# A change to a kernel

A Trainium2 kernel in raw Bass. Each change is traced through the code before it is run; then its result is given, and at the end why.

## The inputs

From the reference program:

~~~python
D_MODEL = 1024
BATCH = 1
SEQ = 256
DEPTH = 1
GRID_W = 64
CTX_LEN = 256
N_HEADS = 16
Q_RANK = 256
KV_RANK = 128
NOPE_DIM = 64
ROPE_DIM = 32
V_DIM = 64
ROPE_THETA = 10000.0
Q_BLOCK = 128
ATTN_SCALE = (NOPE_DIM + ROPE_DIM) ** -0.5
CONV_CH = D_MODEL
CONV_WIDTH = 31
CONV_HALF = CONV_WIDTH // 2
P_HEADS = 8
N_KEYS = 128
N_EXPERTS = N_KEYS * N_KEYS
P_DK = 256
P_TOPK = 16
P_CHUNK = 128
EPS = 1e-6
OFF_Q = 0
OFF_KV = Q_RANK
OFF_CONV = Q_RANK + KV_RANK + ROPE_DIM
OFF_GATE = OFF_CONV + 2 * CONV_CH
N_IN = OFF_GATE + 2 * D_MODEL
CHUNK = 64
QBLOCK = 128
SB_HEADS = 8
SB_HEAD_DIM = 64
SB_WIDTH = SB_HEADS * SB_HEAD_DIM
HG_HEADS = 8
HG_KDIM = 64
HG_VDIM = 64
HG_WIDTH = HG_HEADS * HG_KDIM
HG_VWIDTH = HG_HEADS * HG_VDIM
N_BRANCHES = 2
N_GROUPS = 4
EXPERTS_PER_GROUP = 4
N_EXPERTS_2 = N_GROUPS * EXPERTS_PER_GROUP
TOP_K_INNER = 2
D_EXPERT = 512
IN_COLS = 3 * SB_WIDTH + 2 * HG_WIDTH + 2 * HG_VWIDTH + N_BRANCHES * D_MODEL
_drawn_inputs = setup_inputs
def setup_inputs(seed=0):
    out = dict(first_inputs(seed))
    for name, value in second_inputs(seed + 1).items():
        if name != "x":
            out[name + "_2"] = value
    return out
def setup_inputs(seed=0):
    import zlib
    import numpy as np
    out = dict(_drawn_inputs(seed))
    spreads = {}
    factors = {'q_norm_g': 8.0,
     'kv_norm_g': 3.707,
     'conv_b': 2.738,
     'conv_ln_g': 2.699,
     'conv_ln_b': 5.574,
     'ln1_g_2': 3.234,
     'hg_norm_g_2': 15.208,
     'hg_lb_logits_2': 6.24,
     'b_router_expert_2': 59.312,
     'final_g_2': 7.487,
     'ln2_g_2': 8.0,
     'b_router_group_2': 8.0}
    for name, (base, spread) in spreads.items():
        noise = np.random.default_rng([zlib.crc32(name.encode()), seed]).standard_normal(out[name].shape)
        drawn = base * np.exp(spread * noise) if base else spread * noise
        out[name] = __import__('jax').numpy.asarray(drawn.astype(out[name].dtype))
    for name, factor in factors.items():
        out[name] = (out[name] * factor).astype(out[name].dtype)
    return out
~~~

## The kernel

This version passes the check below. Parts that the changes do not touch are left out, as marked.

~~~python
from contextlib import ExitStack
import numpy as np
import concourse.bass as bass
from concourse import mybir
F32 = mybir.dt.float32
F32R = mybir.dt.float32r
I32 = mybir.dt.int32
U32 = mybir.dt.uint32
ALU = mybir.AluOpType
ACT = mybir.ActivationFunctionType
AX = mybir.AxisListType
P = 128
D = 1024
T = 256
TT = T // P
K = D // P
EPS = 1e-6
SLOT = 4096
RING = 3
# ... lines 20 to 22 left out
ATTN_SCALE = (NOPE + ROPE) ** -0.5
TAPS = 31
HALF = TAPS // 2
# ... lines 26 to 32 stand in the diff
AT_OUT = AT_O + SPLIT_O
AT_PQ = AT_OUT + SPLIT_OUT
SPLITS = AT_PQ + SPLIT_PQ
SPLIT2 = [p for p in range(16) if p // 2 != 2]
ROWS = [(0, 1, 16), (1, 4, 8), (4, 8, 4), (8, 16, 2)]
EARLY = TOPU + MID
MAIN = NKEYS - EARLY
PRE = EARLY // 2
DVE_B = 5
MID_LOADS = [16 * (MID // 6)] * 3 + [0]
# ... lines 43 to 60 left out
for _name, _n in (("mod1", 4), ("first", 2), ("w_in", 1), ("rest", 14), ("w_uq", 1), ("w_ukv", 1),
                  ("w_pw", 2), ("w_o", 2), ("w_out", 2), ("w_pq", 4), ("keys", 1), ("early_u", TOPU // 4),
                  ("w_in2", 9), ("branch2", 2), ("w_out2", 1), ("moe", 48)):
    STREAM[_name] = BLOCKS
# ... lines 65 to 71 stand in the diff
    n_units = HEADS * TT
    order, done = [("S", 0), ("S", 1)], 0
    for n in range(n_units):
        if n + 2 < n_units:
            order.append(("S", n + 2))
        conv = [("C", i) for i in range(done, conv_steps(n))]
        done = conv_steps(n)
# ... lines 79 to 111 left out
def tile_plan():
    readers, first = [], {}
    def add(name, n, reader):
        first[name] = len(readers)
# ... lines 116 to 125 left out
    at = {}
# ... lines 127 to 151 left out
def build(nc, w, out):
    readers, TILE, ATT = tile_plan()
    order = attention_order()
    with ExitStack() as ctx:
        def sb(name, shape, dt=F32):
            return ctx.enter_context(nc.sbuf_tensor(name, shape, dt))
        def sem(name):
            return ctx.enter_context(nc.semaphore(name))
# ... lines 160 to 163 left out
        def rounded(*places):
            out, at = [], 0
            with ExitStack() as under:
                for name, start, *shape in places:
                    if start > at:
                        under.enter_context(nc.sbuf_tensor(name + "_before", [P, start - at], F32))
# ... lines 170 to 172 left out
        ring, ring_r = zip(*(sb_both(f"ring{i}", [P, SLOT]) for i in range(RING)))
        xh, xh_r = sb_both("xh", [P, 2, K, T])
        work, work_r = sb_both("work", [P, 2048])
        xT = xh[:, 0]
        hT = xh[:, 1]
# ... lines 178 to 188 left out
        top_lo, top_hi2 = rounded(("top_lo", TOPU * T + 18432, K, T), ("top_hi2", TOPU * T + 20480, D))
# ... lines 190 to 193 left out
        pick = sb("pick", [P, 3, T])
# ... lines 195 to 202 left out
        psD_all = ctx.enter_context(nc.psum_tensor("psD", [P, 2048], F32))
        psD = [psD_all[:, 512 * i:512 * (i + 1)] for i in range(4)]
        psY = ctx.enter_context(nc.psum_tensor("psY", [P, 2048], F32))
        ident, ones, iota = cst[:, 0:128], cst[:, 128:256], cst[:, 256:384]
# ... lines 207 to 219 left out
        def wk(at, n, aside=False):
# ... lines 221 to 252 left out
        eqa = psY.rearrange("p (n m) -> p n m", n=PH * TOPK)
        qpT = ar(0, 16, T)
        gate_all = ar(0, NKEYS, T)
        conv_w = pick[:].rearrange("p a t -> p (a t)")[:, 0:K * TAPS]
        xn = ar(14336, K, T)
        csq = ar(12288, K, T)
# ... lines 259 to 264 stand in the diff
            return (hi1_a, hi1_b, hi1_c)[c % 3] if c < SPLIT_IN else top_hi[c % 3]
        def split_at(rings, c):
            idx, f = split_block(c)
            return rings[idx % RING][:, f * D:(f + 1) * D]
        def split2_at(rings, d):
            p = SPLIT2[d // 2]
            f = 2 * (p % 2) + d % 2
            return rings[(STREAM["w_in2"] + 1 + p // 2) % RING][:, f * D:(f + 1) * D]
# ... lines 273 to 289 stand in the diff
        lmask = ar(0, LEVELS, P).bitcast(U32)
        cst2 = ar(896, 3, P)
        tri_lt, tri_gt, blk64 = cst2[:, 0, :], cst2[:, 1, :], cst2[:, 2, :]
# ... lines 293 to 330 left out
        w_loaded = [sem(f"w_loaded{i}") for i in range(RING)]
# ... lines 332 to 354 left out
        split_done, merged_hi_ready, merged_lo_ready = sem("split_done"), sem("merged_hi_ready"), sem("merged_lo_ready")
        x_ready = sem("x_ready")
# ... lines 357 to 363 stand in the diff
        early_done, early_ready, early_gated = sem("early_done"), sem("early_ready"), sem("early_gated")
        mid_used, mid_ready, mid_gated = sem("mid_used"), sem("mid_ready"), sem("mid_gated")
        usum_part = sem("usum_part")
        u_done, usum_ready, gelu_done, v_done = sem("u_done"), sem("usum_ready"), sem("gelu_done"), sem("v_done")
        wgt_ready, wgt_hi_ready, wgt_lo_ready = sem("wgt_ready"), sem("wgt_hi_ready"), sem("wgt_lo_ready")
        u_hi_ready, u_lo_ready, v_hi_ready, v_lo_ready = (
            sem("u_hi_ready"), sem("u_lo_ready"), sem("v_hi_ready"), sem("v_lo_ready"))
        col_loaded = [sem(f"col_loaded{i}") for i in range(4)]
        x_stored, x_back, h_hi_ready, h_split = sem("x_stored"), sem("x_back"), sem("h_hi_ready"), sem("h_split")
# ... lines 373 to 399 left out
        def _(sp):
            def load(idx, src, n=SLOT):
                if idx >= RING:
                    sp.wait_ge(w_used, idx - RING + 1)
                sp.dma_start(ring[idx % RING][:, 0:n], src).then_inc(w_loaded[idx % RING], 16)
# ... lines 405 to 421 left out
            for i in range(4):
                load(STREAM["w_pq"] + i, w["w_pq"][i])
                if i == 1:
                    sp.wait_ge(x_ready, K)
                    sp.dma_start(x_kept, xT.rearrange("p k t -> p (k t)")).then_inc(x_stored, 16)
            load(STREAM["keys"], w["keys"], 2048)
            at = STREAM["early_u"]
            with sp.Fori(0, TOPU // 12) as it:
                for j in range(RING):
                    sp.wait_ge(w_used, it * RING + (at + j - RING + 1))
                    slot = (at + j) % RING
                    sp.dma_start(ring[slot][:], w["early_u"][bass.ds(it * RING + j, 1)]
                                 .rearrange("a p n -> (a p) n")).then_inc(w_loaded[slot], 16)
            for b in range(TOPU // 12 * RING, TOPU // 4):
                load(at + b, w["early_u"][b])
            def unit(u, src):
                sp.dma_start(col_slot[u % 4], src).then_inc(col_loaded[u % 4], 16)
            for m in range(MID // 2):
                if m < 3:
                    sp.wait_ge(w_used, STREAM["w_in2"] - 2 + m // 2)
                else:
# ... lines 443 to 452 stand in the diff
                    sp.wait_ge(v_done, it * 8 + (2 * u - 6))
                    unit(u, w["early_v"][bass.ds(it * 4 + u, 1)].rearrange("a p n -> (a p) n"))
            for u in range(PRE - PRE % 4, PRE + 4):
                sp.wait_ge(v_done, 2 * u - 6)
                unit(u, w["early_v"][u] if u < PRE else w["tables"][u - PRE])
            with sp.Fori(1, MAIN // 4) as it:
                for c in range(4):
                    sp.wait_ge(v_done, it * 4 + (EARLY + c - 3))
                    unit(PRE + c, w["tables"][bass.ds(it * 4 + c, 1)].rearrange("a p n -> (a p) n"))
            sp.wait_ge(v_done, EARLY)
            sp.dma_start(in2_early[0], w["w_in2"][0]).then_inc(out2_loaded, 16)
            sp.dma_start(in2_early[1], w["w_in2"][1]).then_inc(x_stored, 16)
            sp.wait_ge(u_done, MAIN)
            sp.dma_start(xT.rearrange("p k t -> p (k t)"), x_kept).then_inc(x_back, 16)
            sp.wait_ge(v_done, NKEYS)
# ... lines 468 to 504 left out
            for i in (0, 2):
                sp.wait_ge(out_ready, OUT_AT[i + 1])
                sp.dma_start(out[:, OUT_AT[i] * T:OUT_AT[i + 1] * T],
                             hT[:, OUT_AT[i]:OUT_AT[i + 1], :].rearrange("p k t -> p (k t)")).then_inc(stored, 16)
            sp.wait_ge(stored, 64)
        @block.tensor
        def _(pe):
            def use(idx):
                pe.wait_ge(w_loaded[idx % RING], 16 * (idx // RING + 1))
# ... lines 514 to 519 left out
            def group(dst, pairs, frees=0, after=None):
                for i, (a, b) in enumerate(pairs):
                    if after:
                        pe.wait_ge(after[0], after[1] + i + 1)
# ... lines 524 to 692 left out
            def plain(ps, wt, f, src, after, step, frees):
                for k in range(K):
                    if after and k % step == 0:
                        pe.wait_ge(after, k // step + 1)
# ... lines 697 to 747 left out
            def top_u(it, c):
# ... lines 749 to 751 left out
                split(ps, SPLITS + c, it * 12 + (SPLITS + c + 1), h_hi, top_lo, 1 if c % 4 == 0 else 0).then_inc(early_done, 1)
# ... lines 753 to 755 left out
            for c in range(TOPU % 12):
                top_u(TOPU // 12, c)
            pe.wait_ge(early_ready, TOPU // 2 + 2)
# ... lines 759 to 764 left out
                        last.then_inc(w_used, 1)
                last.then_inc(tile_ready, 1)
            pe.wait_ge(pick_ready, 2)
# ... lines 768 to 784 stand in the diff
                pe.wait_ge(gate_copied, n + 1)
                pe.wait_ge(early_gated, n + 1)
                pe.wait_ge(a_ready, n + 1)
                pe.wait_ge(b_same, n + 1)
                for i in range(8):
                    if i == DVE_B:
                        pe.wait_ge(b_ready, n + 1)
                    at = (8 * (n % 2) + i) * P
                    last = nc.tensor.matmul(psD_all[:, at:at + P], one_a[:, n % 2, i, :], one_b[:, n % 2, i, :],
# ... lines 794 to 800 stand in the diff
                                     start=(k == 0), stop=(k == K - 1), skip_group_check=True)
                    last = nc.tensor.matmul(bank[:, 0:T], lo[:, k * P:(k + 1) * P], h_hi[:, k, :],
                                            start=False, stop=(k == K - 1), skip_group_check=True)
                last.then_inc(u_done, 1)
            def expert_v(nth, b, v_lo, first=False, last_column=False):
                pe.wait_ge(wgt_lo_ready, nth + 1)
                pe.wait_ge(v_lo_ready, nth + 1)
                for t in range(TT):
                    for i, (wgt, v) in enumerate(((wgt_hi, v_hi[b]), (wgt_hi, v_lo), (wgt_lo, v_hi[b]))):
                        for h in range(2):
                            last = nc.tensor.matmul(psY[:, t * D + h * 512:t * D + (h + 1) * 512],
                                                    wgt[:, b, t * P:(t + 1) * P], v[:, h * 512:(h + 1) * 512],
                                                    start=first and i == 0, stop=False, skip_group_check=True)
                    if last_column and t == 0:
                        last.then_inc(y_turned, 1)
                last.then_inc(v_done, 1)
            def early_v(nth, e, first=False):
# ... lines 818 to 824 stand in the diff
                for e in range(8):
                    early_v(it * 8 + e, e)
            for e in range(PRE // 4 * 8, EARLY):
                early_v(e, e)
            pe.wait_ge(h_split, 3 * K)
            expert_u(0, 0)
            with pe.Fori(0, MAIN // 4 - 1) as it:
# ... lines 832 to 834 left out
            for c in range(4):
                if c < 3:
                    expert_u(MAIN - 4 + c + 1, c + 1)
                main_v(MAIN - 4 + c, c, c == 3)
            pe.wait_ge(usum_ready, MAIN)
# ... lines 840 to 846 left out
            for m in range(4):
                if m % 2 == 0:
                    pe.wait_ge((out2_loaded, x_stored)[m // 2], 16 * (1 + m // 2))
# ... lines 850 to 853 left out
            def by_token(n, wt, t, frees):
                ps = tile(n)
                group(ps[:, :], [(hT[:, k, t * P:(t + 1) * P], wt[:, k * 512:(k + 1) * 512]) for k in range(K)],
                      frees).then_inc(tile_ready, 1)
            def second_pair(i, n):
# ... lines 859 to 865 stand in the diff
                                         h2_lo if n < 6 else h2_lo_last, (1 - n % 2) * (1 - j))
                last.then_inc(tile_ready, 1)
# ... lines 868 to 975 left out
            group(ps[0:20, 0:T], [(w_router[:, k, :], hT[:, k, :]) for k in range(K)],
                  after=(h_part, 2 * K)).then_inc(tile_ready, 1)
# ... lines 978 to 1002 left out
            def gate_up(bank, t, side, slot):
                for k in range(K):
# ... lines 1005 to 1008 left out
                    for lo in (0, 64):
                        col = 32 * lo + (k % 4) * 512
# ... lines 1011 to 1110 left out
        def _(act):
            step = [0]
            def seq(ins):
                step[0] += 1
                ins.then_inc(act_step, 1)
                act.wait_ge(act_step, step[0])
            def fn(dst, src, f, **kw):
                return nc.scalar.activation(dst, src, f, **kw)
# ... lines 1119 to 1212 left out
            for m in range(8):
                ps = take(TILE[f"k{m}"])
                fn(kT[0:NOPE, 2 * m, :], ps[0:NOPE, :], ACT.Copy)
                fn(kT[0:NOPE, 2 * m + 1, :], ps[NOPE:2 * NOPE, :], ACT.Copy).then_inc(tile_free["act"], 1)
                ps = take(TILE[f"v{m}"])
                fn(V[:, m // 2, (m % 2) * 512:(m % 2 + 1) * 512], ps[:, :], ACT.Copy).then_inc(tile_free["act"], 1)
# ... lines 1219 to 1230 left out
            def turned(n):
# ... lines 1232 to 1235 left out
                fn(PT[:, h % 4, :, t * P:(t + 1) * P], aux(2 + n % 2).rearrange("p (j q) -> p j q", j=4),
                   ACT.Copy).then_inc(pt_copied, 1)
# ... lines 1238 to 1252 left out
            for c in range(3, SPLIT_O + SPLIT_OUT):
                if c in (5, 7, 9, 11):
                    m = (c - 5) // 2
                    act.wait_ge(merged_ready, m + 1)
                    fn(flat(merged_hi[:, 2 * m:2 * m + 2, :]), flat(merged[:, 2 * m:2 * m + 2, :]),
                       ACT.Copy).then_inc(merged_hi_ready, 1)
# ... lines 1259 to 1263 left out
            act.wait_ge(x_stored, 16)
            for k in range(K):
                act.wait_ge(h_part, k + 1)
                fn(h_hi[:, k, :], hT[:, k, :], ACT.Copy).then_inc(h_hi_ready, 1)
            weight_round(AT_PQ + 2)
            for m in range(8):
# ... lines 1270 to 1273 left out
                fn(flat(qpT[:, 2 * m:2 * m + 2, :]), ps[:, :], ACT.Copy).then_inc(tile_free["act"], 1)
            for n in range(8):
                t, g = divmod(n, 4)
                ps = take(TILE["scores"] + n)
                fn(sc[:, t, 4 * g:4 * g + 4, :].rearrange("p a b -> p (a b)"), ps[:, :],
                   ACT.Copy).then_inc(tile_free["act"], 1)
# ... lines 1280 to 1285 stand in the diff
                act.wait_ge(early_done, 2 * n + 2)
# ... lines 1287 to 1292 stand in the diff
                    g = chosen[:, 2, t * P:(t + 1) * P]
                    fn(g, g, ACT.Exp).then_inc(gexp_ready, 1)
            by_tok = gate_all.rearrange("p e t -> p t e")
            act.wait_ge(pick_ready, 2)
            act.sem_inc(gate_copied, 2)
            def one_hot(it, h):
                b = one_b[:, h, DVE_B:]
                act.wait_ge(b_diff, it * 2 + (h + 1))
# ... lines 1301 to 1333 stand in the diff
                    act.wait_ge(col_loaded[e // 2 % 4], turn * 16 + (16 + MID_LOADS[e // 2 % 4]))
                act.wait_ge(v_done, nth - 1)
                fn(v_hi[e % 2], early_half(col_slot, e), ACT.Copy).then_inc(v_hi_ready, 1)
            def u_next(it, c):
# ... lines 1338 to 1340 left out
                act.wait_ge(col_loaded[unit % 4], it * 16 + (16 * (unit // 4 + 1) + MID_LOADS[unit % 4]))
                fn(u_hi[c % 2], col_slot[unit % 4][:, 0:D], ACT.Copy).then_inc(u_hi_ready, 1)
            def v_next(it, c):
                act.wait_ge(v_done, it * 4 + (EARLY + c - 1))
                fn(v_hi[c % 2], col_slot[(PRE + c) % 4][:, D:2 * D], ACT.Copy).then_inc(v_hi_ready, 1)
            def expert_gelu(n, c):
                act.wait_ge(u_done, n + 1)
                fn(usum[:, c % 2, :], psD[c % 2][:, T:2 * T], ACT.Copy).then_inc(usum_part, 1)
                act.wait_ge(usum_ready, n + 1)
                fn(gel[:, c % 2, :], usum[:, c % 2, :], ACT.Gelu).then_inc(gelu_done, 1)
# ... lines 1351 to 1372 left out
            for h in range(2):
                fn(yT[:, 0, h * 512:(h + 1) * 512], psY[:, h * 512:(h + 1) * 512], ACT.Copy).then_inc(y_first, 1)
            act.wait_ge(v_done, NKEYS)
            fn(yT[:, 1, 512:D], psY[:, D + 512:2 * D], ACT.Copy).then_inc(y_copied, 1)
# ... lines 1377 to 1388 left out
            for k in range(K):
                act.wait_ge(h_part, K + k + 1)
                fn(h2_hi[:, k, :], hT[:, k, :], ACT.Copy).then_inc(h_hi_ready, 1)
            def round2(d):
                idx = STREAM["w_in2"] + 1 + SPLIT2[d // 2] // 2
                act.wait_ge(w_loaded[idx % RING], 16 * (idx // RING + 1))
                if d >= 3:
                    act.wait_ge(split_done, S2 + d - 2)
                fn(hi2(d), split2_at(ring, d), ACT.Copy).then_inc(u_hi_ready, 1)
# ... lines 1398 to 1403 left out
            for t in range(TT):
                ps = take(TILE["vs"] + t)
                fn(vs[:, t, :], ps[:, :], ACT.Copy).then_inc(tile_free["act"], 1)
# ... lines 1407 to 1475 left out
            fn(logitsT[0:20, :], ps[0:20, 0:T], ACT.Copy).then_inc(tile_free["act"], 1)
            for n in range(4):
                ps = take(TILE["hrow"] + n)
                fn(hrow_hi[:, n // 2, (n % 2) * 512:(n % 2 + 1) * 512], ps[:, :], ACT.Copy).then_inc(hrow_hi_ready, 1)
# ... lines 1480 to 1483 left out
            def seated_out(pair, quarter, count, bank):
                act.wait_ge(seated_done, count)
                fn(flat(seated[pair % 2][:, 2 * quarter:2 * quarter + 2, :]), psD[bank][:, :],
                   ACT.Copy).then_inc(seated_ready, 1)
# ... lines 1488 to 1491 left out
            def turn(it, t, ahead=True):
# ... lines 1493 to 1498 left out
                fn(flat(hidT), psD[2][:, :], ACT.Copy).then_inc(hidT_ready, 1)
                if ahead:
                    seated_out(t // 2 + 1, 2 * (t % 2) + 1, it * 8 + (2 * t + 6), 0)
                for side, bank in ((0, 1), (1, 3)):
                    act.wait_ge(down_done, it * 8 + (2 * t + side + 1))
                    for half in range(2):
                        fn(yrow_hi[64 * side:64 * (side + 1), 512 * half:512 * (half + 1)],
                           psD[bank][64 * half:64 * (half + 1), :], ACT.Copy).then_inc(yrow_hi_ready, 1)
# ... lines 1507 to 1518 left out
            for i in (1, 3):
                act.wait_ge(out_ready, OUT_AT[i + 1])
                act.dma_start(out[:, OUT_AT[i] * T:OUT_AT[i + 1] * T],
                              hT[:, OUT_AT[i]:OUT_AT[i + 1], :].rearrange("p k t -> p (k t)")).then_inc(stored, 16)
        @block.gpsimd
        def _(pool):
# ... lines 1525 to 1534 left out
            for k in range(K):
                pool.wait_ge(h_hi_ready, k + 1)
                nc.gpsimd.tensor_tensor(h1_lo[:, k, :], hT[:, k, :], h1_hi[:, k, :].bitcast(F32),
                                        ALU.subtract).then_inc(h_split, 1)
            for c in range(SPLITS + TOPU):
                if c == SPLIT_IN:
                    pool.wait_ge(u_lo_ready, c)
                    pool.wait_ge(krope_ready, 1)
                    for j in range(2):
                        src = krope[64:96, j * T:(j + 1) * T].rearrange("p (a t) -> p a t", a=1).broadcast_to([32, HEADS, T])
                        nc.gpsimd.tensor_copy(kT[64:96, :, j * T:(j + 1) * T], src).then_inc(kr_spread, 1)
                    pool.wait_ge(kr_spread, 2)
                if c == AT_PQ + 2:
                    for k in range(K):
                        pool.wait_ge(h_hi_ready, K + k + 1)
                        nc.gpsimd.tensor_tensor(top_lo[:, k, :], hT[:, k, :], h_hi[:, k, :].bitcast(F32),
                                                ALU.subtract).then_inc(h_split, 1)
# ... lines 1552 to 1581 stand in the diff
                pool.wait_ge(u_hi_ready, U2 + d + 1)
                nc.gpsimd.tensor_tensor(split2_at(ring_r, d), split2_at(ring, d), hi2(d).bitcast(F32),
                                        ALU.subtract).then_inc(u_lo_ready, 1)
        @block.vector
        def _(dve):
            step = [0]
            def seq(ins):
                step[0] += 1
                ins.then_inc(dve_step, 1)
                dve.wait_ge(dve_step, step[0])
# ... lines 1592 to 1598 left out
            tt, ts, stt = nc.vector.tensor_tensor, nc.vector.tensor_scalar, nc.vector.scalar_tensor_tensor
# ... lines 1600 to 1604 left out
            def inverse(name, dim, n=T):
# ... lines 1606 to 1609 left out
                ts(wk(0, n, aside), aux(i % 2)[:, 0:n], 1.0 / dim, EPS, ALU.mult, ALU.add).then_inc(stat_used, 1)
# ... lines 1611 to 1616 left out
            nc.vector.memset(psY[:, 1024:2048], 0.0).then_inc(y_zero, 1)
# ... lines 1618 to 1628 left out
            for k in range(K):
                ts(hT[:, k, :], xn[:, k, :], gx[:, 0, k:k + 1], mod[:, k, 0:1], ALU.mult, ALU.add).then_inc(h_ready, 1)
# ... lines 1631 to 1743 left out
            def normed(j, dst, gain, done, shift=None):
# ... lines 1745 to 1750 left out
                for k in range(K + 1):
                    if k < K:
                        at.append(mark(stt(dst[:, k, :], xT[:, k, :], gain(k), r, ALU.mult, ALU.mult)))
                    if k:
                        dve.wait_ge(dve_step, at[k - 1])
                        ts(dst[:, k - 1, :], dst[:, k - 1, :], shift(k - 1), None, ALU.add).then_inc(done, 1)
# ... lines 1757 to 1774 left out
            for t in range(TT):
# ... lines 1776 to 1798 left out
                tt(gt, bt, bt[:, :, 0:1].broadcast_to([P, PH, TOPK]), ALU.subtract).then_inc(dmax_ready, 1)
# ... lines 1800 to 1818 left out
                mark(ts(cdec[:, 1, :], cdec[:, 0, :], 7, None, ALU.logical_shift_right))
                seq(ts(cdec[:, 0, :], cdec[:, 0, :], NKEYS - 1, None, ALU.bitwise_and))
                mark(nc.vector.tensor_copy(chosen[:, 0, t * P:(t + 1) * P], cdec[:, 0, :]))
                seq(nc.vector.tensor_copy(cstart, cdec[:, 1, :]))
                seq(tt(cj, cpos, cstart, ALU.subtract))
                seq(tt(eqa, each(iota[:, 0:TOPK]), along(cj), ALU.is_equal))
# ... lines 1825 to 1828 left out
            for t in range(TT):
                ps = take(TILE["trans"] + t)
                nc.vector.tensor_copy(pick[:, :, t * P:(t + 1) * P],
                                      ps[:, 0:3 * P].rearrange("p (a t) -> p a t", a=3)).then_inc(pick_ready, 1)
# ... lines 1833 to 1860 stand in the diff
            def v_rest(nth, b, lo, a):
                dve.wait_ge(v_hi_ready, nth + 1)
                tt(lo, a, v_hi[b].bitcast(F32), ALU.subtract).then_inc(v_lo_ready, 1)
            def main_rest(n, c):
                v_rest(n + EARLY, c % 2, *(x[(PRE + c) % 4][:, D:2 * D] for x in (col_lo, col_slot)))
            def weights_split(nth, b, g):
                nc.vector.tensor_copy(wgt_hi[:, b, :], g).then_inc(wgt_hi_ready, 1)
                dve.wait_ge(wgt_hi_ready, nth + 1)
                tt(wgt_lo[:, b, :], g, wgt_hi[:, b, :].bitcast(F32), ALU.subtract).then_inc(wgt_lo_ready, 1)
            def early_rest(nth, e):
                v_rest(nth, e % 2, early_half(col_lo, e), early_half(col_slot, e))
            def early(nth, e):
                dve.wait_ge(v_done, nth - 1)
                g = gate_all[:, bass.ds(nth, 1), :].rearrange("p a t -> p (a t)")
                weights_split(nth, e % 2, g)
                early_rest(nth, e)
            def column(n, c, gate):
                dve.wait_ge(usum_part, n + 1)
                tt(usum[:, c % 2, :], psD[c % 2][:, 0:T], usum[:, c % 2, :], ALU.add).then_inc(usum_ready, 1)
                dve.wait_ge(gelu_done, n + 1)
                g = gel[:, c % 2, :]
# ... lines 1882 to 1907 stand in the diff
            for e in range(PRE // 4 * 8, EARLY):
                early(e, e)
# ... lines 1910 to 1912 left out
            with dve.Fori(0, MAIN // 4 - 1) as it:
                for c in range(4):
                    column(it * 4 + c, c, gate_all[:, bass.ds(it * 4 + (EARLY + c), 1), :])
                    u_rest(it * 4 + (c + 2), c + 2)
                    main_rest(it * 4 + (c + 1), c + 1)
            for c in range(4):
                n = MAIN - 4 + c
                column(n, c, gate_all[:, EARLY + n:EARLY + n + 1, :])
# ... lines 1921 to 1924 left out
            dve.wait_ge(v_done, NKEYS)
            dve.wait_ge(v_done, MAIN)
            nc.vector.tensor_copy(yT[:, 1, 0:512], psY[:, D:D + 512]).then_inc(y_copied, 1)
            seq(tt(both_g, vcol("final_g", 0, K), vcol("ln1_g", 0, K), ALU.mult))
            dve.wait_ge(x_back, 16)
            for k in range(K + 1):
# ... lines 1931 to 1935 left out
                if k:
                    dve.wait_ge(x_ready, K + k)
                    ts(xg[:, k - 1, :], xT[:, k - 1, :], both_g[:, k - 1:k], None, ALU.mult).then_inc(xg_ready, 1)
# ... lines 1939 to 1954 left out
            for k in range(K):
                stt(hT[:, k, :], xT[:, k, :], both_g[:, k:k + 1], r, ALU.mult, ALU.mult).then_inc(h_part, 1)
# ... lines 1957 to 1974 left out
            def weights(level):
                if level >= 2:
                    dve.wait_ge(el_ready, level - 1)
                if level <= 6:
# ... lines 1979 to 1983 left out
                    tt(d[:, :, 1, :], v[:, :, 1, :], mid, ALU.subtract).then_inc(dl_ready, 1)
# ... lines 1985 to 1989 left out
                else:
                    u, v, d = (x.rearrange("p a (c s) -> p a c s", c=4) for x in (cum, cum_wide, Dl))
                    def end(c):
# ... lines 1993 to 2343 left out
~~~

## The check

Each version is built for the chip and then run in the instruction-level simulator with its race detector on. The run must end, and the outputs must be finite and agree with the reference within bounds. A version can fail by a data race, a semaphore race, a deadlock, NaN or inf, wrong values, a read of memory that it has not written, or a refusal by the build. The simulator fills memory that was never written with NaN and refuses most reads of bytes that still belong to an earlier tile. The race detector takes semaphore waits and drains, with what follows from them, as order. Queue order serves between TensorE's matmuls and transposes, except in the row-tile case below; on another engine it does not order a compute instruction's write after an earlier compute instruction's read, whatever the distance. It also counts as data races, when nothing orders them, two engines on one PSUM bank and 32-partition quadrant, reads included; two matmuls from different row tiles of one tiling mode into one bank and quadrant; and two Pool instructions in which different Q7 cores both read or both write the same 16 partitions, the cores being counted from each operand's start partition. A wait on an engine's compute instruction covers its earlier compute instructions. Most reads of SBUF or PSUM bytes last written under another tensor's name are refused, padding included.

## Change 1, to the kernel above

~~~diff
--- before.py
+++ after.py
@@ -26,7 +26,8 @@
 PH, TOPK, NKEYS = 8, 16, 128
 TOPU = 44
 MID = 24
-LEAD = 12
+LEAD = 24
+PARTS = 3 * D // P
 CANDS = 72
 SPLIT_IN, SPLIT_O, SPLIT_OUT, SPLIT_PQ = 28, 8, 6, 14
 AT_O = SPLIT_IN
@@ -65,7 +66,11 @@
     BLOCKS += _n
 STATS = ["x", "ctx", "q", "kv", "mean", "var", "x1", "x2", "xb", "x3", "x4"]
 def mid_done(n):
-    return LEAD + (MID * K - LEAD) * n // (T // 8) if n else 0
+    return LEAD + (MID * PARTS - LEAD) * n // (T // 8) if n else 0
+def mid_pairs(n):
+    return mid_done(n + 1) // (2 * PARTS)
+def mid_rounded(n):
+    return min(MID, mid_done(n) // PARTS + 3)
 def conv_steps(n):
     return 6 + (K * K - 6) * n // (HEADS * TT - 1)
 def attention_order():
@@ -259,6 +264,8 @@
         one_a = work[:, :].rearrange("p (b t e) -> p b t e", b=2, t=8)
         one_b = ring[(STREAM["w_in2"] + 2) % RING][:, 2048:4096].rearrange("p (b t e) -> p b t e", b=2, t=8)
         iota8 = iota.rearrange("p (a e) -> p a e", a=1).broadcast_to([P, 8, P])
+        def mid_weights(rings, col):
+            return rings[col // 2 % 3][:, (col % 2) * D:(col % 2 + 1) * D]
         h_hi, h_lo = xh_r[:, 0], xh_r[:, 1]
         top_hi = [work_r[:, 0:D], work_r[:, D:2 * D], top_hi2]
         def split_hi(c):
@@ -273,17 +280,18 @@
         def hi2(d):
             return ((hi2_a, hi2_a), (hi2_b, hi2_late_b), (hi2_c, hi2_late_c))[d % 3][int(SPLIT2[d // 2] >= 8)]
         h2_hi, h2_lo_last = work_r[:, :].rearrange("p (k t) -> p k t", k=K), xh_r[:, 1]
-        U2, S2 = SPLITS + TOPU + MAIN, SPLITS + TOPU
+        MID_AT = SPLITS + TOPU
+        U2, S2 = MID_AT + MID + MAIN, MID_AT + MID
         usum = work[:, 0:512].rearrange("p (b t) -> p b t", b=2)
         gel = work[:, 512:1024].rearrange("p (b t) -> p b t", b=2)
         wgt_hi, wgt_lo = (work_r[:, lo:lo + 512].rearrange("p (b t) -> p b t", b=2) for lo in (1024, 1536))
         SPLIT0 = STREAM["w_in2"] % RING
         col_slot, col_lo = ([r[(SPLIT0 + i // 2) % RING][:, (i % 2) * 2 * D:(i % 2 + 1) * 2 * D] for i in range(4)]
                             for r in (ring, ring_r))
-        hi_slot, hi_plain = (r[(SPLIT0 + 2) % RING] for r in (ring_r, ring))
+        hi_slot = ring_r[(SPLIT0 + 2) % RING]
         u_hi, v_hi = ([hi_slot[:, (2 * i + j) * D:(2 * i + j + 1) * D] for j in range(2)] for i in range(2))
-        mid_act = [a.rearrange("p (e t) -> p e t", e=8)
-                   for a in (xh[:, 0].rearrange("p k t -> p (k t)"), hi_plain[:, 0:2048], col_slot[3])]
+        mid_hi = [col_lo[3][:, 0:D], col_lo[3][:, D:2 * D], hi_slot[:, 0:D]]
+        iota_wide = psY[:, 0:P]
         def early_half(slots, e):
             return slots[e // 2 % 4][:, (e % 2) * D:(e % 2 + 1) * D]
         yT = ar(0, TT, D)
@@ -357,7 +365,7 @@
         sc_ready = sem("sc_ready")
         dmax_ready, gexp_ready = sem("dmax_ready"), sem("gexp_ready")
         chosen_ready, pick_ready = sem("chosen_ready"), sem("pick_ready")
-        a_same, a_ready, b_same, b_ready = sem("a_same"), sem("a_ready"), sem("b_same"), sem("b_ready")
+        a_ready, b_same, b_ready = sem("a_ready"), sem("b_same"), sem("b_ready")
         b_diff, b_square = sem("b_diff"), sem("b_square")
         gb_done, gate_copied = sem("gb_done"), sem("gate_copied")
         y_zero = sem("y_zero")
@@ -443,10 +451,7 @@
                     sp.wait_ge(mid_used, m - 2)
                 unit(m % 3, w["mid_u"][m])
             for u in range(4):
-                if u < 3:
-                    sp.wait_ge(mid_used, MID // 2 - 2 + u)
-                else:
-                    sp.wait_ge(mid_gated, 2)
+                sp.wait_ge(mid_used, min(MID // 2 - 2 + u, MID // 2))
                 unit(u, w["early_v"][u])
             with sp.Fori(1, PRE // 4) as it:
                 for u in range(4):
@@ -768,17 +773,29 @@
             pe.sem_inc(early_gated, 2)
             pe.sem_inc(gb_done, 2)
             def mid_step(i):
-                col, k = divmod(i, K)
+                col, part = divmod(i, PARTS)
                 m, j = divmod(col, 2)
-                if j + k == 0:
-                    pe.wait_ge(col_loaded[m % 3], 16 * (m // 3 + 1))
-                    if m >= 2:
-                        pe.wait_ge(mid_ready, m - 1)
-                at = j * D + k * P
-                last = nc.tensor.matmul(psY[:, 1024 + 512 * (m % 2) + j * T:1024 + 512 * (m % 2) + (j + 1) * T],
-                                        col_slot[m % 3][:, at:at + P], hT[:, k, :], start=(k == 0), stop=(k == K - 1))
-                if j == 1 and k == K - 1:
-                    last.then_inc(mid_used, 1)
+                if part == 0:
+                    pe.wait_ge(u_hi_ready, MID_AT + col + 1)
+                    if col == 0:
+                        pe.wait_ge(h_split, 3 * K)
+                    if j == 0 and m >= 2:
+                        pe.wait_ge(mid_gated, m - 1)
+                if part == 2 * K:
+                    pe.wait_ge(u_lo_ready, MID_AT + col + 1)
+                ps = psY[:, 1024 + 512 * (m % 2) + j * T:1024 + 512 * (m % 2) + (j + 1) * T]
+                if part < 2 * K:
+                    k, which = divmod(part, 2)
+                    nc.tensor.matmul(ps, mid_hi[col % 3][:, k * P:(k + 1) * P], (h_hi, h_lo)[which][:, k, :],
+                                     start=(part == 0), stop=False)
+                else:
+                    k = part - 2 * K
+                    last = nc.tensor.matmul(ps, mid_weights(col_lo, col)[:, k * P:(k + 1) * P], h_hi[:, k, :],
+                                            start=False, stop=(k == K - 1))
+                    if k == 0:
+                        last.then_inc(split_done, 1)
+                    if j == 1 and k == K - 1:
+                        last.then_inc(mid_used, 1)
             for n in range(T // 8):
                 for i in range(mid_done(n), mid_done(n + 1)):
                     mid_step(i)
@@ -794,7 +811,7 @@
                                             start=True, stop=True)
                 last.then_inc(gb_done, 1)
             def expert_u(n, c):
-                pe.wait_ge(u_lo_ready, n + (SPLITS + TOPU + 1))
+                pe.wait_ge(u_lo_ready, n + (MID_AT + MID + 1))
                 bank, lo = psD[c % 2], col_lo[(PRE + c) % 4]
                 for k in range(K):
                     nc.tensor.matmul(bank[:, :], u_hi[c % 2][:, k * P:(k + 1) * P], xh_r[:, :, k, :],
@@ -818,7 +835,7 @@
                 expert_v(nth, e % 2, early_half(col_lo, e), first)
             def main_v(n, c, last_column=False):
                 expert_v(n + EARLY, c % 2, col_lo[(PRE + c) % 4][:, D:2 * D], False, last_column)
-            pe.wait_ge(mid_ready, MID // 2)
+            pe.wait_ge(mid_gated, MID // 2)
             for e in range(8):
                 early_v(e, e, e == 0)
             with pe.Fori(1, PRE // 4) as it:
@@ -859,7 +876,7 @@
                 ps = tile(i)
                 if n in (0, 6):
                     pe.wait_ge(h_split, 4 * K)
-                    pe.wait_ge(h_hi_ready, 4 * K + (n > 0))
+                    pe.wait_ge(h_hi_ready, 3 * K + (n > 0))
                 for j in range(2):
                     d = 2 * SPLIT2.index(n) + j
                     last = split_product(ps[:, j * T:(j + 1) * T], hi2(d), split2_at(ring_r, d), U2 + d + 1, h2_hi,
@@ -1280,6 +1297,12 @@
                 if g == 3:
                     act.wait_ge(tile_free["act"], readers[:TILE["scores"] + n + 1].count("act"))
                     act.sem_inc(sc_ready, 1)
+            def mid_round(col):
+                m = col // 2
+                act.wait_ge(col_loaded[m % 3], 16 * (m // 3 + 1))
+                if col >= 3:
+                    act.wait_ge(split_done, MID_AT + col - 2)
+                fn(mid_hi[col % 3], mid_weights(col_slot, col), ACT.Copy).then_inc(u_hi_ready, 1)
             for n in range(TOPU // 2):
                 if 2 * n + 3 < TOPU:
                     weight_round(SPLITS + 2 * n + 3)
@@ -1287,6 +1310,9 @@
                 fn(flat(gate_all[:, 2 * n:2 * n + 2, :]), psD[n % 2][:, :], ACT.Gelu).then_inc(early_ready, 1)
                 if 2 * n + 4 < TOPU:
                     weight_round(SPLITS + 2 * n + 4)
+                if n == TOPU // 2 - 2:
+                    for col in range(2):
+                        mid_round(col)
                 if n in (TOPU // 3, TOPU // 2 - 3):
                     t = n // (TOPU // 2 - 3)
                     act.wait_ge(dmax_ready, t + 1)
@@ -1301,33 +1327,38 @@
                 fn(b, b, ACT.Square).then_inc(b_square, 1)
                 act.wait_ge(b_square, it * 2 + (h + 1))
                 fn(b, b, ACT.Relu, scale=-1.0, bias=1.0).then_inc(b_ready, 1)
-            def gates_out(it, h, after=gb_done):
-                act.wait_ge(after, it * 2 + (h + 3))
-                fn(by_tok[:, bass.ds(it * 16 + 8 * h, 8), TOPU:],
-                   psD_all[:, 1024 * h:1024 * (h + 1)].rearrange("p (t e) -> p t e", t=8)[:, :, TOPU:],
+            def gates_out(n, after=gb_done):
+                h, first = n % 2, TOPU + 2 * mid_pairs(n)
+                act.wait_ge(after, n + 3)
+                fn(by_tok[:, 8 * n:8 * n + 8, first:],
+                   psD_all[:, 1024 * h:1024 * (h + 1)].rearrange("p (t e) -> p t e", t=8)[:, :, first:],
                    ACT.Copy).then_inc(gate_copied, 1)
-            def mid_gelu(m):
+            def mid_gelu(m, n):
                 act.wait_ge(mid_used, m + 1)
-                fn(mid_act[m // 4][:, 2 * (m % 4):2 * (m % 4) + 2, :].rearrange("p e t -> p (e t)"),
-                   psY[:, 1024 + 512 * (m % 2):1536 + 512 * (m % 2)], ACT.Gelu).then_inc(mid_ready, 1)
+                ps = psY[:, 1024 + 512 * (m % 2):1536 + 512 * (m % 2)].rearrange("p (e t) -> p e t", e=2)
+                fn(ps[:, :, 0:8 * n], ps[:, :, 0:8 * n], ACT.Gelu)
+                fn(gate_all[:, TOPU + 2 * m:TOPU + 2 * m + 2, 8 * n:], ps[:, :, 8 * n:], ACT.Gelu).then_inc(mid_ready, 1)
             one_hot(0, 0)
             one_hot(0, 1)
             act.wait_ge(x_stored, 16)
-            done = 0
+            done, rounded_to = 0, 2
             for n in range(T // 8):
                 it, h = divmod(n, 2)
-                while done < MID // 2 and 2 * K * (done + 1) <= mid_done(n + 1):
-                    mid_gelu(done)
-                    done += 1
+                for col in range(rounded_to, mid_rounded(n)):
+                    mid_round(col)
+                rounded_to = max(rounded_to, mid_rounded(n))
+                for m in range(done, mid_pairs(n)):
+                    mid_gelu(m, n)
+                done = mid_pairs(n)
                 if n + 1 < T // 8:
-                    gates_out(it, h)
+                    gates_out(n)
                 if n + 2 < T // 8:
                     one_hot(it + 1, h)
                 else:
                     act.wait_ge(col_loaded[0], 16 + MID_LOADS[0])
                     act.wait_ge(gb_done, n + 3)
                     fn(v_hi[h], early_half(col_slot, h), ACT.Copy).then_inc(v_hi_ready, 1)
-            gates_out(T // 16 - 1, 1, early_gated)
+            gates_out(T // 8 - 1, early_gated)
             act.wait_ge(gate_copied, T // 8 + 2)
             def v_early(nth, e, turn):
                 if e % 2 == 0:
@@ -1552,30 +1583,31 @@
                 pool.wait_ge(u_hi_ready, c + 1)
                 nc.gpsimd.tensor_tensor(split_at(ring_r, c), split_at(ring, c), split_hi(c).bitcast(F32),
                                         ALU.subtract).then_inc(u_lo_ready, 1)
+                if c >= MID_AT - 18 and c % 2 and c < MID_AT - 2:
+                    k = (c - (MID_AT - 18)) // 2
+                    nc.gpsimd.tensor_copy(h_lo[:, k, :], top_lo[:, k, :]).then_inc(h_split, 1)
+            def mid_rest(col):
+                pool.wait_ge(u_hi_ready, MID_AT + col + 1)
+                nc.gpsimd.tensor_tensor(mid_weights(col_lo, col), mid_weights(col_slot, col),
+                                        mid_hi[col % 3].bitcast(F32), ALU.subtract).then_inc(u_lo_ready, 1)
+            for col in range(2):
+                mid_rest(col)
             pool.wait_ge(pick_ready, 2)
-            with pool.Fori(0, T // 16) as it:
-                for h in range(2):
-                    pool.wait_ge(gb_done, it * 2 + (h + 1))
-                    e2 = pick[:, 1, bass.ds(it * 16 + (8 * h + DVE_B), 8 - DVE_B)].rearrange("p (t a) -> p t a", a=1)
-                    nc.gpsimd.tensor_tensor(one_b[:, h, DVE_B:], iota8[:, 0:8 - DVE_B],
-                                            e2.broadcast_to([P, 8 - DVE_B, P]), ALU.subtract).then_inc(b_diff, 1)
-                    pool.wait_ge(a_same, it * 2 + (h + 1))
-                    g = pick[:, 2, bass.ds(it * 16 + 8 * h, 8)].rearrange("p (t a) -> p t a", a=1)
-                    nc.gpsimd.tensor_tensor(one_a[:, h], one_a[:, h], g.broadcast_to([P, 8, P]),
-                                            ALU.mult).then_inc(a_ready, 1)
-            pool.wait_ge(x_stored, 16)
-            pool.wait_ge(mid_used, MID // 2)
-            pool.wait_ge(mid_gated, 6)
-            for k in range(K):
-                pool.wait_ge(v_done, 12 + 2 * k)
-                nc.gpsimd.tensor_copy(h_hi[:, k, :], hT[:, k, :]).then_inc(h_hi_ready, 1)
-                pool.wait_ge(v_done, 13 + 2 * k)
-                pool.wait_ge(h_hi_ready, 2 * K + k + 1)
-                nc.gpsimd.tensor_tensor(h_lo[:, k, :], hT[:, k, :], h_hi[:, k, :].bitcast(F32),
-                                        ALU.subtract).then_inc(h_split, 1)
+            rested = 2
+            for n in range(T // 8):
+                pool.wait_ge(gb_done, n + 1)
+                e2 = pick[:, 1, 8 * n + DVE_B:8 * n + 8].rearrange("p (t a) -> p t a", a=1)
+                nc.gpsimd.tensor_tensor(one_b[:, n % 2, DVE_B:], iota8[:, 0:8 - DVE_B],
+                                        e2.broadcast_to([P, 8 - DVE_B, P]), ALU.subtract).then_inc(b_diff, 1)
+                upto = mid_rounded(n - 1) if n else 2
+                for col in range(rested, upto):
+                    mid_rest(col)
+                rested = max(rested, upto)
+            for col in range(rested, MID):
+                mid_rest(col)
             pool.wait_ge(blk2["qks"], 4)
             for k in range(K):
-                pool.wait_ge(h_hi_ready, 3 * K + k + 1)
+                pool.wait_ge(h_hi_ready, 2 * K + k + 1)
                 nc.gpsimd.tensor_tensor(h2_lo[:, k, :], hT[:, k, :], h2_hi[:, k, :].bitcast(F32),
                                         ALU.subtract).then_inc(h_split, 1)
             for d in range(2 * len(SPLIT2)):
@@ -1833,28 +1865,44 @@
             dve.wait_ge(pick_ready, 2)
             dve.sem_inc(tile_free["dve"], 2)
             by_tok = gate_all.rearrange("p e t -> p t e")
-            def gate_early(it, h, after=gate_copied):
-                dve.wait_ge(after, it * 2 + (h + 3))
-                a = by_tok[:, bass.ds(it * 16 + 8 * h, 8), 0:TOPU]
-                tt(a, psD_all[:, 1024 * h:1024 * (h + 1)].rearrange("p (t e) -> p t e", t=8)[:, :, 0:TOPU], a,
+            def gate_early(n, after=gate_copied):
+                h, end = n % 2, TOPU + 2 * mid_pairs(n)
+                dve.wait_ge(after, n + 3)
+                if mid_pairs(n):
+                    dve.wait_ge(mid_ready, mid_pairs(n))
+                a = by_tok[:, 8 * n:8 * n + 8, 0:end]
+                tt(a, psD_all[:, 1024 * h:1024 * (h + 1)].rearrange("p (t e) -> p t e", t=8)[:, :, 0:end], a,
                    ALU.mult).then_inc(early_gated, 1)
-            def of_token(what, at, n):
-                return pick[:, what, bass.ds(at, n)].rearrange("p (t a) -> p t a", a=1).broadcast_to([P, n, P])
-            def gate_rows(it, h):
-                dve.wait_ge(gb_done, it * 2 + (h + 1))
-                tt(one_a[:, h], iota8, of_token(0, it * 16 + 8 * h, 8), ALU.is_equal).then_inc(a_same, 1)
-                tt(one_b[:, h, 0:DVE_B], iota8[:, 0:DVE_B], of_token(1, it * 16 + 8 * h, DVE_B),
-                   ALU.is_equal).then_inc(b_same, 1)
+            def mid_gate(m, n):
+                dve.wait_ge(mid_ready, m + 1)
+                dve.wait_ge(gate_copied, n + 2)
+                a = gate_all[:, TOPU + 2 * m:TOPU + 2 * m + 2, 0:8 * n]
+                ps = psY[:, 1024 + 512 * (m % 2):1536 + 512 * (m % 2)].rearrange("p (e t) -> p e t", e=2)
+                tt(a, ps[:, :, 0:8 * n], a, ALU.mult).then_inc(mid_gated, 1)
+            iota5 = iota_wide.rearrange("p (a e) -> p a e", a=1).broadcast_to([P, DVE_B, P])
+            def gate_rows(n):
+                h = n % 2
+                dve.wait_ge(gb_done, n + 1)
+                for i in range(8):
+                    t = 8 * n + i
+                    last = ts(one_a[:, h, i, :], iota_wide, pick[:, 0, t:t + 1], pick[:, 2, t:t + 1],
+                              ALU.is_equal, ALU.mult)
+                last.then_inc(a_ready, 1)
+                b = pick[:, 1, 8 * n:8 * n + DVE_B].rearrange("p (t a) -> p t a", a=1).broadcast_to([P, DVE_B, P])
+                tt(one_b[:, h, 0:DVE_B], iota5, b, ALU.is_equal).then_inc(b_same, 1)
             dve.wait_ge(early_ready, TOPU // 2 + 2)
-            for h in range(2):
-                gate_rows(0, h)
-            with dve.Fori(1, T // 16) as it:
-                for h in range(2):
-                    gate_rows(it, h)
-                    gate_early(it - 1, h)
-            gate_early(T // 16 - 1, 0)
+            seq(nc.vector.tensor_copy(iota_wide, iota))
+            gate_rows(0)
+            gate_rows(1)
+            for n in range(T // 8):
+                if n + 2 < T // 8:
+                    gate_rows(n + 2)
+                if n + 1 < T // 8:
+                    gate_early(n)
+                for m in range(mid_pairs(n - 1) if n else 0, mid_pairs(n)):
+                    mid_gate(m, n)
             def u_rest(n, c):
-                dve.wait_ge(u_hi_ready, n + (SPLITS + TOPU + 1))
+                dve.wait_ge(u_hi_ready, n + (MID_AT + MID + 1))
                 unit = (PRE + c) % 4
                 tt(col_lo[unit][:, 0:D], col_slot[unit][:, 0:D], u_hi[c % 2].bitcast(F32),
                    ALU.subtract).then_inc(u_lo_ready, 1)
@@ -1882,26 +1930,17 @@
                 tt(g, g, gate.rearrange("p a t -> p (a t)"), ALU.mult).then_inc(wgt_ready, 1)
                 dve.wait_ge(wgt_ready, n + 1)
                 weights_split(n + EARLY, c % 2, g)
-            def mid_gate(i, lo, n):
-                a = gate_all[:, TOPU + 8 * i + lo:TOPU + 8 * i + lo + n, :]
-                tt(a, a, mid_act[i][:, lo:lo + n, :], ALU.mult).then_inc(mid_gated, 1)
             early_rest(0, 0)
-            gate_early(T // 16 - 1, 1, gb_done)
+            gate_early(T // 8 - 1, gb_done)
             dve.wait_ge(early_gated, T // 8 + 2)
             for e in range(2):
                 weights_split(e, e, gate_all[:, e, :])
                 if e:
                     early_rest(1, 1)
             dve.wait_ge(gate_copied, T // 8 + 2)
-            dve.wait_ge(mid_ready, MID // 2)
-            mid_gate(2, 0, 4)
             for e in range(2, 16):
                 early(e, e % 8)
-                if e == 2:
-                    mid_gate(2, 4, 4)
-                if 4 <= e < 12:
-                    mid_gate((e - 4) // 4, 2 * (e % 4), 2)
-            dve.wait_ge(mid_gated, 10)
+            dve.wait_ge(mid_gated, MID // 2)
             with dve.Fori(2, PRE // 4) as it:
                 for e in range(8):
                     early(it * 8 + e, e)
~~~

### Trace

**Step 1. The hunks in order.**
- Constants: LEAD 24, PARTS 24, `mid_done` over 576 parts, new `mid_pairs` and `mid_rounded`.
- Views: `mid_weights`, `mid_hi` (ring bytes), `iota_wide` (psY columns 0:128). `mid_act`, `hi_plain` and `a_same` go. MID_AT = 100; U2 and S2 move up by 24.
- SP: waits for the first four early_v units.
- PE: `mid_step` becomes three f32r products; `expert_u` count; `mid_gated` waits; `h_hi_ready` 4K becomes 3K.
- ACT: `mid_round`, `mid_gelu` into PSUM and gate_all, `gates_out(n)`.
- Pool: `h_lo` copied from `top_lo`, `mid_rest`, the loop unrolled, the h_hi rebuild removed.
- DVE: `gate_rows` through `ts`, wider `gate_early`, per-pair `mid_gate`.

**Step 2. Schedule numbers.** `mid_done`: 0, 41, 58, 75, ..., 541 (n=30), 558 (n=31), 576 (n=32). `mid_pairs`: 0 at n=0, 1 at n=1, 11 at n=30, 12 at n=31. `mid_rounded`: 3, 4, 5, ..., 24. All 12 pairs and 24 columns are covered.

**Step 3. Do `mid_hi[0]` and `[1]` overwrite live weights?** They are the second half of ring slot SPLIT0+1. The early_u block there is w_in2-2, columns 36..39, so columns 38 and 39. `mid_round(0)` and `(1)` run at n=20 behind `act.wait_ge(early_done, 2 * n + 2)` = 42, after both columns' products. `mid_hi[2]` covers column 40 and is written after the n=21 wait for 44. The source, `col_slot[0]`, needs `w_used` at w_in2-2, which concerns blocks before the last two, so ACT at n=20 does not block PE. The exact releasing lines are left out. No live weight is lost.

**Step 4. Counts on the shared semaphores.** `weight_round(SPLITS+43)` precedes the new rounds at n=20, so `u_hi_ready` is 100 there and column col gives 101+col. Pool gives `u_lo_ready` the same numbers. Main then starts at 124, as `expert_u` and `u_rest` say with `MID_AT + MID + 1`. DVE's main increments come after `mid_gated` 12, hence after all of Pool's. `split_done` gains 24, and S2 follows. `h_hi_ready` loses eight: K, 2K, then h2 at 3K, matching the Pool and PE lines. `h_split` stays K, 2K, 3K, 4K.

**Step 5. Reuse of `mid_hi` and the column slots.** `mid_round(col)` waits `split_done` at 100+col-2, raised by column col-3's first low matmul. That matmul follows PE's 16 high products and its wait on `u_lo_ready`, so both readers are done. SP reloads slot m%3 at `mid_used` m-2, so pair m-3 is finished. For early_v, units 0, 1, 2, 3 wait 10, 11, 12, 12; their slots last held pairs 9, 10, 11, and slot 3 held `mid_hi[0:2]`, free at 12. Nothing overlaps.

**Step 6. Does `h_lo` destroy a live hT?** `h_lo` is hT's place. Copies run at c = 83, 85, ..., 97, k = 0..7. The earlier hT readers are ACT's rounding, Pool's `top_lo` subtraction at c=44 and any PE use in the w_pq stage. Pool queue order alone would not settle its own read before write. The chain does: `h_split`, PE products with `top_lo`, `split_done`, ACT rounds, `u_hi_ready`, Pool. PE's own wait on `h_split` 2K and `weight_round`'s on `split_done` are in left-out lines. `h_hi` is no longer overwritten, since the gelu results moved to gate_all, so the removed rebuild is not needed. The `top_lo` bytes are gate_all experts 116..123; `gates_out(0)` waits `gb_done` 3, and PE raises it after `h_split` 3K. That write is ordered too.

**Step 7. PSUM.** `iota_wide` is bank 0 of psY; mid pairs use banks 2 and 3; gates use psD. The copy into `iota_wide` is under `seq`, so the reads see it. Does `early_v(0)` overwrite it too soon? PE has waited `b_same` 32, whose increment is on the last DVE read. Pair m+2 reuses a bank after `mid_gated` m+1, which follows ACT's gelu and DVE's read. The Trainium skill's PSUM page says a first matmul clears bits over a whole bank, not data: j=1's start comes after j=0's group has stopped, so j=0's sums stand. The gate groups lie in other banks.

**Step 8. Values of a pair.** Take m=0, n=1. `gates_out(0)` wrote raw gates for tokens 0:8, experts from 44. `mid_gelu(0, 1)` puts gelu of tokens 0:8 back in PSUM and of 8: in gate_all. `mid_gate(0, 1)` waits `mid_ready` 1 and `gate_copied` 3, which is 2 plus one `gates_out`, and multiplies tokens 0:8. `gate_early(1)` has end 46, waits `mid_ready` 1, and multiplies tokens 8:16. `gates_out(1)` starts at 46, so it does not overwrite the gelu. At the end, m=11 and n=31: `mid_gate` takes 0:248 with `gate_copied` 33 = 2+31, and `gate_early(31)` takes 248:256 after `gb_done` 34. Each product is formed once.

**Step 9. Can the engines lock up?** PE step n needs rounded columns to at most `mid_done(n)//24 + 1`; ACT has `mid_done(n)//24 + 2` at the top of step n. ACT's waits there are for columns PE finished before step n. For low parts, 24c+16 below about d+35, with d = `mid_done(n-1)`, gives c at most d//24+1; Pool in step n reaches d//24+2. Pool issues `b_diff` for step n before that step's rests, while ACT's rounds of step n-2 precede its wait on `b_diff` n+1. First trip: `one_hot(0, 1)` needs `b_diff` 2, and Pool gives that before `mid_rest(2)`, which waits for ACT's step 0. No cycle there.

A pair's bank is wanted 48 parts after the pair ends, at least two steps later; DVE gates it in step n after PE's gates n. PE step n+2 needs only that. The tail: DVE's `gate_early(31)` waits `gb_done`, ACT's `gates_out(31)` waits `early_gated` 34. No cycle.

**Step 10. Operands.** `ts(one_a[:, h, i, :], iota_wide, pick[:, 0, t:t+1], pick[:, 2, t:t+1], ...)` has one PSUM input and two fp32 scalars of one dtype, legal by the Trainium skill's VectorE page. `mid_gate`, `gate_early` and `iota5` each have one PSUM input. `a_ready` on the eighth `ts` covers the first seven. Pool touches SBUF only. The f32r operands are written through ring_r or xh_r by ACT and Pool. ACT's slice 8n: is never empty (248 at most), and 0:8n begins at 8.

**Step 11. Later experts on DVE.** Expert 44 onward needs `mid_gated` 12, waited before the Fori; experts 0..15 need `early_gated` 34. Both hold.

**Step 12. Weighing.** No fault was found. The riskiest access is Pool's `h_lo` write over hT, closed by `pool.wait_ge(u_hi_ready, c + 1)` with the chain behind it. What remains is left-out lines that might hold an old count. The forecast is that the version passes.

Verdict before the run: it passes the check (chance of passing: 85 in 100).

### Result

The version passed the check. It also gave the right result on a Trainium2 chip.

## Why change 1 passed

A near version deadlocked:

~~~text
DeadlockException: Deadlock detected!
simulate(): machine quiescent with 49 timeline(s) still parked — deadlock:
  core 0 I-11653: parked on SemWait { wait: SyncWait { sync_type: semaphore, id: 163, ant_name: Some("gate_copied"), wait_mode: sem_ge_imm, wait_value: Some(3), wait_reg: None }, receive_overhead_ns: 7 }
  core 0 I-173: parked on SemWait { wait: SyncWait { sync_type: semaphore, id: 168, ant_name: Some("mid_used"), wait_mode: sem_ge_imm, wait_value: Some(2), wait_reg: None }, receive_overhead_ns: 0 }
[cut]
~~~

From that version to this one:

~~~diff
--- before.py
+++ after.py
@@ -1600,7 +1600,10 @@
                 nc.gpsimd.tensor_tensor(one_b[:, n % 2, DVE_B:], iota8[:, 0:8 - DVE_B],
                                         e2.broadcast_to([P, 8 - DVE_B, P]), ALU.subtract).then_inc(b_diff, 1)
-                for col in range(rested, mid_rounded(n)):
+                upto = mid_rounded(n - 1) if n else 2
+                for col in range(rested, upto):
                     mid_rest(col)
-                rested = max(rested, mid_rounded(n))
+                rested = max(rested, upto)
+            for col in range(rested, MID):
+                mid_rest(col)
             pool.wait_ge(blk2["qks"], 4)
             for k in range(K):
~~~

The easiest place to break was Pool's new loop. Each `mid_rest(col)` waits for ACT's rounding (`u_hi_ready` at MID_AT + col + 1), and the same loop raises `b_diff`, which ACT needs.

ACT rounds a column at the top of its step n, after the `one_hot` of tokens n+1, and that waits `b_diff` n+2. Pool raises that count only in its step n+1.

The near version rested up to `mid_rounded(n)` inside step n. At n=0 this is column 2: Pool waits `u_hi_ready` 103, ACT first waits `b_diff` 2 in `one_hot(0, 1)`, and Pool would give that only in step 1. Thus `gates_out(0)` never runs and `gate_copied` stays at 2. The message's wait for 3 is likely DVE's `gate_early(0)`, and the `mid_used` wait for 2 likely SP's load of m=4. Both are downstream of the cycle.

`upto = mid_rounded(n - 1) if n else 2` limits step n to columns that ACT rounds in step n-1. Those follow only `b_diff` n+1, which Pool has already raised in step n. The added loop would rest any columns left over; `mid_rounded(30)` is already 24, so here it has none.

The deciding rule comes from the code: each engine waits in its own program order, so a count due from a later step cannot release an earlier one.

The trace in hindsight. The forecast was right. Step 9 decided it: "Pool gives that before mid_rest(2), which waits for ACT's step 0" names exactly the order that the near version lacked.

One bound in step 9 is false: "24c+16 below about d+35, with d = `mid_done(n-1)`". At n=1, d is 0 and `mid_done(2)` is 58. The conclusion survives, since column 1's low parts start at 40, column 2's at 64, and Pool has reached column 2.

The run settles the doubts about left-out lines in step 3 (the releases of early weights) and step 6 (PE's wait on `h_split` 2K and `weight_round`'s on `split_done`); both steps rested on them. The chip run separately gave the right result.

To carry over. When work that waits on another engine is added to a loop that also raises a count that engine needs, unroll the first trips on both and check that each wait is met by something issued before the other engine's next wait on this loop.
